# A change to a kernel

A Trainium2 kernel in raw Bass. Each change is traced through the code before it is run; then its result is given, and at the end why.

## The inputs

From the reference program:

~~~python
D_MODEL = 1024
BATCH = 1
SEQ = 512
DEPTH = 1
DEC_BATCH = 8
DEC_SEQ = 16
PAST_LEN = 256
CHUNK = 64
N_META = 16
META_CHUNK = -1
Q_BLOCK = 128
D_CONV = D_MODEL
CONV_W = 3
N_HEADS = 8
D_QK = 64
D_V = 2 * D_QK
D_ATTN = N_HEADS * D_V
PROJ_SIZES = (D_CONV, D_CONV, D_CONV, N_HEADS * 2 * D_QK, N_HEADS * 2 * D_QK, D_ATTN, D_MODEL, D_MODEL)
PROJ_SPLITS = (D_CONV, 2 * D_CONV, 3 * D_CONV, 3 * D_CONV + N_HEADS * 2 * D_QK, 3 * D_CONV + N_HEADS * 4 * D_QK, 3 * D_CONV + N_HEADS * 4 * D_QK + D_ATTN, 3 * D_CONV + N_HEADS * 4 * D_QK + D_ATTN + D_MODEL)
D_PROJ = 3 * D_CONV + N_HEADS * 4 * D_QK + D_ATTN + 2 * D_MODEL
N_GROUPS = 4
EXP_PER_GROUP = 8
N_EXPERTS = N_GROUPS * EXP_PER_GROUP
TOP_K_INNER = 2
D_EXPERT = D_MODEL // 4
ALPHA = (2.0 * DEPTH) ** 0.25
BETA = (8.0 * DEPTH) ** -0.25
LN_EPS = 1e-5
RMS_EPS = 1e-5
kernel_name = 'hybrid_conv_diffattn_hmoe_stream_step'
_drawn_inputs = setup_inputs
def setup_inputs(seed: int = 0) -> dict:
    key = jax.random.key(seed)
    ks = jax.random.split(key, 24)
    nrm = jax.random.normal
    f32 = jnp.float32
    return {
        'x_prompt': nrm(ks[0], (BATCH, SEQ, D_MODEL), f32),
        'x_sample': nrm(ks[1], (DEC_BATCH, DEC_SEQ, D_MODEL), f32),
        'cache_k': nrm(ks[2], (DEPTH, DEC_BATCH, N_META + PAST_LEN, N_HEADS, 2 * D_QK), f32),
        'cache_v': nrm(ks[3], (DEPTH, DEC_BATCH, N_META + PAST_LEN, N_HEADS, D_V), f32),
        'state_conv': nrm(ks[4], (DEPTH, DEC_BATCH, CONV_W - 1, D_CONV), f32),
        'meta_tokens': nrm(ks[5], (N_META, D_MODEL), f32),
        'w_in': nrm(ks[6], (DEPTH, D_MODEL, D_PROJ), f32) * D_MODEL ** -0.5,
        'conv_w': nrm(ks[7], (DEPTH, CONV_W, D_CONV), f32) * CONV_W ** -0.5,
        'lambda_qk': nrm(ks[8], (DEPTH, 4, D_QK), f32) * 0.1,
        'subln_g': 1.0 + 0.02 * nrm(ks[9], (DEPTH, D_V), f32),
        'w_branch': nrm(ks[10], (DEPTH, 2, D_CONV, D_MODEL), f32) * D_CONV ** -0.5,
        'w_out': nrm(ks[11], (DEPTH, D_MODEL, D_MODEL), f32) * (D_MODEL ** -0.5 * BETA),
        'ln1_g': 1.0 + 0.02 * nrm(ks[12], (DEPTH, D_MODEL), f32),
        'ln1_b': 0.02 * nrm(ks[13], (DEPTH, D_MODEL), f32),
        'w_group': nrm(ks[14], (DEPTH, D_MODEL, N_GROUPS), f32) * D_MODEL ** -0.5,
        'b_group': 0.01 * nrm(ks[15], (DEPTH, N_GROUPS), f32),
        'w_router': nrm(ks[16], (DEPTH, D_MODEL, N_EXPERTS), f32) * D_MODEL ** -0.5,
        'b_router': 0.01 * nrm(ks[17], (DEPTH, N_EXPERTS), f32),
        'w_gate_up': nrm(ks[18], (DEPTH, N_EXPERTS, D_MODEL, 2 * D_EXPERT), f32) * D_MODEL ** -0.5,
        'w_down': nrm(ks[19], (DEPTH, N_EXPERTS, D_EXPERT, D_MODEL), f32) * (D_EXPERT ** -0.5 * BETA),
        'ln2_g': 1.0 + 0.02 * nrm(ks[20], (DEPTH, D_MODEL), f32),
        'ln2_b': 0.02 * nrm(ks[21], (DEPTH, D_MODEL), f32),
    }
def setup_inputs(seed=0):
    import zlib
    import numpy as np
    out = dict(_drawn_inputs(seed))
    spreads = {}
    factors = {'subln_g': 6.148, 'b_group': 174.034, 'b_router': 8.0, 'ln2_g': 25.573, 'ln2_b': 23.831}
    for name, (base, spread) in spreads.items():
        noise = np.random.default_rng([zlib.crc32(name.encode()), seed]).standard_normal(out[name].shape)
        drawn = base * np.exp(spread * noise) if base else spread * noise
        out[name] = jnp.asarray(drawn.astype(out[name].dtype))
    for name, factor in factors.items():
        out[name] = (out[name] * factor).astype(out[name].dtype)
    return out
~~~

## The kernel

This version passes the check below. Parts that the changes do not touch are left out, as marked.

~~~python
from contextlib import ExitStack
import concourse.bass as bass
import numpy as np
from concourse import mybir
F32 = mybir.dt.float32
F32R = mybir.dt.float32r
U32 = mybir.dt.uint32
I32 = mybir.dt.int32
ALU = mybir.AluOpType
ACT = mybir.ActivationFunctionType
AX = mybir.AxisListType
P = 128
D = 1024
KT = D // P
META, SEQ, STREAMS, NEW, PAST = 16, 512, 8, 16, 256
# ... lines 16 to 20 left out
QB = SEQ // P
# ... lines 22 to 36 left out
COL = {"h": 0, "bg": D, "cg": 2 * D, "q": 3 * D, "k": 4 * D, "v": 5 * D, "gc": 6 * D, "ga": 7 * D}
UNITS = ["h", "cg", "bg", "gc", "ga", "k", "v", "q"]
NU = len(UNITS)
C_ID, C_SPREAD, C_MASK, C_UPPER = 0, 128, 384, 640
C_GROUP, C_EXPERT, C_BLOCK, C_FIRST, C_SIGN, C_TOKEN, C_COLUMN = 768, 800, 832, 848, 880, 881, 892
# ... lines 42 to 61 left out
def wait(eng, sem, value):
    if not isinstance(value, int) or value > 0:
        eng.wait_ge(sem, value)
# ... lines 65 to 68 left out
def project_and_attend(nc, d, keep):
    with ExitStack() as ctx:
        sb = lambda name, shape, dt=F32: ctx.enter_context(nc.sbuf_tensor(name, shape, dt))
        pb = lambda name, shape: ctx.enter_context(nc.psum_tensor(name, shape, F32))
        sem = lambda name: ctx.enter_context(nc.semaphore(name))
        yc, ya, const = keep["yc"], keep["ya"], keep["const"]
# ... lines 75 to 83 left out
        h_buf, u_buf, conv = (lo_place(*x) for x in (("h_buf", [P, T], F32, at), ("u_buf", [P, T], F32, at + T), ("conv", [P, TOK], F32, at + 2 * T)))
        u_hist = sb("u_hist", [P, STREAMS, NEW + 2])
        u_last = sb("u_last", [P, KT, 18])
        hist_T = sb("hist_T", [P, KT, 19])
        taps = hist_T[:, :, 16:19]
        gate = sb("gate", [P, 2, TOK])
        kT, vT, qT = sb("kT", [P, T]), sb("vT", [P, T]), sb("qT", [P, TOK])
        q_maps = sb("q_maps", [P, STREAMS, 32])
# ... lines 92 to 98 stand in the diff
        lam = sb("lam", [P, 8])
        lam_in, lam_tmp = sb("lam_in", [P, 256]), sb("lam_tmp", [P, 64])
        x_rows = [buf[:, 8 * n:8 * n + 8, :].rearrange("p a b -> p (a b)") for buf in (k_cache, v_cache) for n in range(2)]
        x_rows.append(kcT[:, 0:D])
        meta_rows = kcT[0:META, D:2 * D]
        state_rows = mixT[0:20, 0:2, :].rearrange("p a b -> p (a b)")
        last_rows = mixT[0:18, 0:2, :].rearrange("p a b -> p (a b)")
        gated = kT[:, 0:TOK]
        square, root, ones, eps, gain = sb("square", [P, TOK]), sb("root", [P, TOK]), sb("ones", [P, P]), sb("eps", [P, 1]), sb("gain", [P, 2])
# ... lines 108 to 114 stand in the diff
        names = ["ident_in", "const_in", "meta_in", "state_in", "ones_ready", "lam_in_sem", "lam_sums", "lam_exp",
                 "turned", "turned_hi", "turned_lo", "meta_turned", "meta_hi", "meta_lo", "state_turned", "hist_done", "split_hi", "split_lo", "half_done", "hist_ready",
# ... lines 117 to 123 stand in the diff
        gate_stored = [sem("a_gate_stored0"), sem("a_gate_stored1")]
        gate_in = [sem("a_gate_in0"), sem("a_gate_in1")]
        evicted = [sem("a_evicted0"), sem("a_evicted1")]
        scores = [s["scores0"], s["scores1"]]
        max_ready = [s["max_ready0"], s["max_ready1"]]
        exp_done = [s["exp_done0"], s["exp_done1"]]
        block = ctx.enter_context(nc.Block())
        fill_t = lambda i, n: 10 * i - 8 + n
        fill_o = lambda i, n: 7 * i - 7 + n
        rows_t = lambda i, n: n if isinstance(i, int) and i == 0 else fill_t(i, T_ROWS + n)
        fill_s = lambda i, n: 5 * (i - 1) + n
        T_SAMPLE, T_PROMPT, T_ROWS = 3, 4, 8
# ... lines 136 to 157 left out
        def _(sp):
            sp.dma_start(const[:, C_ID:C_ID + P], d["const"][:, C_ID:C_ID + P]).then_inc(s["ident_in"], 16)
            for b in range(TB):
                src = d["x_prompt"][0, P * b:P * (b + 1), :] if b < QB else d["x_sample"].rearrange("s q d -> (s q) d")
                sp.dma_start(x_rows[b], src).then_inc(x_in[b], 16)
# ... lines 163 to 166 left out
            def load_branch(br, m, par):
                n = BRANCH[br] + m
                view = d["w_branch"][0, br].rearrange("(k p) n -> p k n", p=P)
                src = view[:, :, P * m:P * m + P] if isinstance(m, int) else view[:, :, bass.ds(sp.snap(P * m), P)]
                gate_src = d["gates"][br, bass.ds(m if isinstance(m, int) else sp.snap(m), 1)].rearrange("a p t -> p (a t)")
                sp.wait_ge(s["split_lo"], n - 1)
                sp.dma_start(w_raw[:, par], src).then_inc(w_in_sem[par], 16)
# ... lines 174 to 180 left out
            def body(i, units, attend):
# ... lines 182 to 185 left out
                for u, name in enumerate(UNITS):
                    n = NU * i + u
                    src = w_view[:, :, bass.ds(sp.snap(i * P + COL[name]) if not isinstance(i, int) else i * P + COL[name], P)]
                    wait(sp, s["split_lo"], n - 1)
                    if attend or u > 0:
                        sp.dma_start(w_raw[:, u % 2], src).then_inc(w_in_sem[u % 2], 16)
                    if u == 6:
                        for name, buf, done in (("cache_k", k_cache, "k_cache_in"), ("cache_v", v_cache, "v_cache_in")):
# ... lines 194 to 196 left out
                            if isinstance(i, int) and i == 0:
                                sp.wait_ge(s["turned"], TB)
# ... lines 199 to 205 left out
            for k in range(2):
                sp.dma_start(keep["w_out_raw"][:, k], d["w_out"][0, P * k:P * (k + 1), :]).then_inc(keep["w_out_in"][k], 16)
        @block.gpsimd
        def _(g):
            g.wait_ge(x_in[TB - 1], 16)
            g.dma_start(const[:, P:C_COLUMN], d["const"][:, P:C_COLUMN]).then_inc(s["const_in"], 16)
            g.dma_start(lam_in[:], d["lambda_qk"].rearrange("l a b -> l (a b)").to_broadcast((P, 256))).then_inc(s["lam_in_sem"], 16)
        @block.tensor
        def _(pe):
            def turn_tile(b):
                pe.wait_ge(x_in[b], 16)
                wait(pe, s["turned_lo"], b - 1)
                for k in range(KT):
                    last = pe.transpose(bank_s[b % 2][:, P * k:P * (k + 1)], x_rows[b][:, P * k:P * (k + 1)], ident)
                last.then_inc(s["turned"], 1)
# ... lines 221 to 247 left out
            def unit(i, u, attend):
# ... lines 249 to 253 left out
                for half in range(2):
                    wait(pe, evicted[half], n)
# ... lines 256 to 306 left out
            def sample_scores(i):
                pe.wait_ge(s["q_maps_ready"], i)
                pe.wait_ge(s["t_free"], fill_t(i, 3))
                pe.wait_ge(s["o_free"], fill_o(i, 2) + 1)
                for g in range(2):
# ... lines 312 to 316 left out
                    pe.matmul(bank_s[g][:, 3 * P:4 * P], q_all, kT[:, META + SEQ:T], start=True, stop=True).then_inc(scores[g], 1)
            def sample_turn(i):
                pe.wait_ge(s["r_free"], 2 * i)
# ... lines 320 to 326 left out
            def sample_values(i):
                pe.wait_ge(s["v_cache_in"], 48 * i)
                pe.wait_ge(s["t_free"], fill_t(i, T_SAMPLE) + 1)
                pe.wait_ge(s["o_free"], fill_o(i, O_ROWS) + 1)
                for g in range(2):
                    cols = slice(P * g, P * (g + 1))
                    for t in range(OWN):
                        for j in range(4):
                            pe.matmul(bank_o[32 * j:32 * (j + 1), cols], probT[:, g, P * t + 32 * j:P * t + 32 * (j + 1)],
                                      v_cache[:, OWN * (4 * g + j) + t, :], start=(t == 0), stop=False)
                    pe.matmul(bank_o[:, cols], probT[:, g, 2 * P:3 * P], v_cache[:, 16, :], start=False, stop=False)
                    last = pe.matmul(bank_o[:, cols], probT[:, g, 3 * P:4 * P], v_rows[:, 4, :], start=False, stop=True)
                last.then_inc(s["o_full"], 1)
            def sample_merge(i):
                pe.wait_ge(s["o_free"], fill_o(i, O_SAMPLE) + 1)
                for g in range(2):
                    last = pe.matmul(bank_o[:, 0:P], o_rows[:, g, :], const[:, C_SPREAD + P * g:C_SPREAD + P * (g + 1)],
                                     start=(g == 0), stop=(g == 1))
                last.then_inc(s["o_full"], 1)
            def prompt_scores(i, b):
                for m in range(2):
                    wait(pe, exp_done[m], fill_s(i, 1 + b))
                    r = slice(64 * m, 64 * m + 64)
                    w = keys(b)
                    last = pe.matmul(bank_s[m][:, 0:min(w, 512)], qT[r, P * b:P * (b + 1)], kT[r, 0:min(w, 512)], start=True, stop=True)
                    if w > 512:
                        last = pe.matmul(bank_s[m][:, 512:w], qT[r, P * b:P * (b + 1)], kT[r, 512:w], start=True, stop=True)
                    last.then_inc(scores[m], 1)
# ... lines 355 to 367 stand in the diff
            def turn_rows(i, n):
                src, u = ((kT, 5), (vT, 6))[n]
                for half in range(2):
                    pe.wait_ge(evicted[half], NU * i + u + 1)
                wait(pe, s["t_free"], rows_t(i, n))
                for t in range(QB):
                    last = pe.transpose(bank_t[:, P * t:P * (t + 1)], src[:, META + P * t:META + P * (t + 1)], ident)
# ... lines 375 to 381 stand in the diff
                pe.matmul(bank_o[:], ones[:], square[:, 0:SEQ], start=True, stop=True).then_inc(s["o_full"], 1)
            def turn_last():
                pe.wait_ge(s["hist_ready"], KT)
                for half in range(2):
                    pe.wait_ge(evicted[half], NU * HEADS)
                    for k in range(4):
                        last = pe.transpose(bank_u[half][0:18, P * k:P * (k + 1)], u_last[:, 4 * half + k, :], ident)
# ... lines 389 to 428 left out
        def _(act):
            def split(i, u, pair=None):
                n = NU * i + u if pair is None else 2 * pair + u
                act.wait_ge(w_in_sem[u % 2], 16 * ((NU // 2) * i + u // 2 + 1 if pair is None else pair + 1))
                wait(act, s["half_done"], 2 * (n - 1))
                act.copy(w_hi[:, u % 2], w_raw[:, u % 2]).then_inc(s["split_hi"], 1)
            def take_tile(b):
                act.wait_ge(s["turned"], b + 1)
                act.copy(x_hi[:, :, META + P * b:META + P * (b + 1)], bank_s[b % 2][:].rearrange("p (k c) -> p k c", k=KT)).then_inc(s["turned_hi"], 1)
            def take_meta():
                act.wait_ge(s["meta_turned"], 1)
                act.copy(x_hi[:, :, 0:META], bank_t[:, 0:P].rearrange("p (k c) -> p k c", k=KT)).then_inc(s["meta_hi"], 1)
            for rows, src in ((slice(0, 16), d["state_conv"][0].rearrange("s j d -> (s j) d")), (slice(16, 19), d["conv_w"][0])):
                act.dma_start(state_rows[rows], src).then_inc(s["state_in"], 16)
# ... lines 443 to 450 left out
            act.copy(hist_T[:], bank_u[1][:, 0:20 * KT].rearrange("p (k c) -> p k c", k=KT)[:, :, 0:19]).then_inc(s["hist_done"], 1)
            take_tile(3)
            take_tile(4)
            def evict_half(i, u, half):
# ... lines 455 to 458 left out
                if name in ("gc", "ga") and half == 0:
                    wait(act, gate_stored[name == "ga"], 16 * i)
                if name == "h" and half == 0:
                    for x in range(2):
                        wait(act, evicted[x], NU * (i - 1) + 2)
                if name in ("k", "q") and half == 0 and not (isinstance(i, int) and i == 0):
                    act.wait_ge(s["scores1"], fill_s(i, 4) + 1)
                if name == "q" and half == 0:
                    wait(act, s["q_maps_ready"], i)
                act.wait_ge(s["half_done"], 2 * n + half + 1)
                src = bank_u[half][:, 0:hi - lo]
# ... lines 470 to 475 left out
                elif name == "q":
                    ins = act.copy(qT[:, lo - META:hi - META], src)
# ... lines 478 to 484 left out
            def take_cache_last(i, f):
                act.wait_ge(s["o_full"], fill_o(i, f // 2) + 1)
                act.copy(kcT[:, 4 * P * f:4 * P * (f + 1)], bank_o[:]).then_inc(s["o_free"], 1)
            def take_cache(i, f):
                act.wait_ge(s["t_full"], fill_t(i, f // 2) + 1)
                w = P * min(4, 17 - 4 * f)
                act.copy(kcT[:, 4 * P * f:4 * P * f + w], bank_t[:, 0:w]).then_inc(s["t_free"], 1)
            def take_probT(i):
                act.wait_ge(s["o_full"], fill_o(i, O_TURN) + 1)
                act.copy(probT[:, 1, :], bank_o[:]).then_inc(s["o_free"], 1)
            def exponent(i, n, w):
                for m in range(2):
                    act.wait_ge(max_ready[m], fill_s(i, n) + 1)
                    if n > 1:
                        act.wait_ge(s["mix_ready"], 4 * (i - 1) + n - 1)
                    act.activation(prob[:, m, 0:w], bank_s[m][:, 0:w], ACT.Exp, bias=neg_max[:, m:m + 1], scale=SCALE,
                                   accum_out=row_sum[:, m:m + 1]).then_inc(exp_done[m], 1)
# ... lines 502 to 508 stand in the diff
                act.activation(square[:, first:first + w], bank_o[:, 0:w], ACT.Square).then_inc(s["o_free"], 1)
            def take_rows(i, n):
                if n == 0:
                    wait(act, s["kv_stored"], 96 * i)
                rows = (k_rows, v_rows)[n]
                act.wait_ge(s["t_full"], rows_t(i, n) + 1)
                act.copy(rows[:, 0:QB, :], bank_t[:].rearrange("p (t c) -> p t c", c=P)).then_inc(s["t_free"], 1)
                act.wait_ge(s["r_full"], 2 * i + n + 1)
                act.copy(rows[:, 4, :], bank_r[:, 0:P])
                act.copy(rows[0:META, 5, :], bank_r[0:META, P:2 * P]).then_inc(s["r_free"], 1)
                act.wait_ge(s["t_free"], rows_t(i, n) + 1)
                act.wait_ge(s["r_free"], 2 * i + n + 1)
                which = "kv"[n]
                out = d["new_" + which + "_prompt"][0, 0, :, bass.ds(i, 1), :].rearrange("t a c -> t (a c)")
                act.dma_start(out[0:META, :], rows[0:META, 5, :]).then_inc(s["kv_stored"], 16)
                act.dma_start(out[META:META + SEQ, :].rearrange("(b p) c -> p b c", p=P), rows[:, 0:QB, :]).then_inc(s["kv_stored"], 16)
                out = d["new_" + which + "_sample"][0, :, :, bass.ds(i, 1), :].rearrange("s q a c -> (s q) (a c)")
                act.dma_start(out, rows[:, 4, :]).then_inc(s["kv_stored"], 16)
            def take_roots(i):
                act.wait_ge(s["o_full"], fill_o(i, O_NORM) + 1)
                if not (isinstance(i, int) and i == 1):
                    act.wait_ge(s["normed"], i - 1)
                act.activation(root[:, SEQ:TOK], bank_n, ACT.Sqrt, bias=eps[:, 0:1], scale=1.0 / P)
                act.activation(root[:, 0:SEQ], bank_o[:], ACT.Sqrt, bias=eps[:, 0:1], scale=1.0 / P).then_inc(s["o_free"], 1)
# ... lines 533 to 542 left out
            def split_conv():
# ... lines 544 to 546 left out
                for k in range(KT):
                    act.copy(x_hi[:, k, 0:TOK], yc[:, k]).then_inc(s["yc_hi_done"], 1)
            def split_head(k):
                act.wait_ge(s["normed"], k + 1)
                act.copy(ya_hi[:, k], ya[:, k]).then_inc(s["ya_hi_done"], 1)
            def open_gate(br, m, par):
                act.wait_ge(gate_in[par], 16 * (KT // 2 * br + 1) + (16 * (m // 2) if isinstance(m, int) else 8 * (m - par)))
                act.activation(gate[:, par, :], gate[:, par, :], ACT.Sigmoid).then_inc(s["gate_ready"], 1)
# ... lines 555 to 605 left out
            def second_branch(q, par, end):
# ... lines 607 to 612 left out
                act.wait_ge(s["merged_done"], m + 1)
                act.copy(one(x_hi, m), one(yc, m)).then_inc(s["merged_hi"], 1)
# ... lines 615 to 617 left out
        def _(v):
            def split(i, u, pair=None):
                n = NU * i + u if pair is None else 2 * pair + u
                v.wait_ge(s["split_hi"], n + 1)
                v.tensor_tensor(w_lo[:, u % 2], w_raw[:, u % 2], w_hi[:, u % 2].bitcast(F32), ALU.subtract).then_inc(s["split_lo"], 1)
            def take_tile(b):
                at = slice(META + P * b, META + P * (b + 1))
                v.wait_ge(s["turned_hi"], b + 1)
                v.tensor_tensor(x_lo[:, :, at], bank_s[b % 2][:].rearrange("p (k c) -> p k c", k=KT), x_hi[:, :, at].bitcast(F32),
                                ALU.subtract).then_inc(s["turned_lo"], 1)
            def take_meta():
                v.wait_ge(s["meta_hi"], 1)
                v.tensor_tensor(x_lo[:, :, 0:META], bank_t[:, 0:P].rearrange("p (k c) -> p k c", k=KT), x_hi[:, :, 0:META].bitcast(F32),
                                ALU.subtract).then_inc(s["meta_lo"], 1)
# ... lines 632 to 642 left out
            def prepare():
                v.tensor_scalar(gain[:, 1:2], gain[:, 0:1], 1.0 - LAM_INIT, None, ALU.mult)
                v.wait_ge(s["lam_in_sem"], 16)
                for x in range(2):
                    v.tensor_tensor_reduce(lam_tmp[:], lam_in[:, 128 * x:128 * x + 64], lam_in[:, 128 * x + 64:128 * x + 128],
                                           1.0, 0.0, ALU.mult, ALU.add, lam[:, x:x + 1])
                    v.drain()
                v.sem_inc(s["lam_sums"], 1)
                v.wait_ge(s["lam_exp"], 1)
                v.scalar_tensor_tensor(lam[:, 4:5], lam[:, 3:4], -LAM_INIT, lam[:, 2:3], ALU.add, ALU.subtract)
# ... lines 653 to 658 stand in the diff
                n = NU * i + 1
                for half in range(2):
                    lo, hi = HALF * half, HALF * (half + 1)
                    v.wait_ge(evicted[half], n)
                    v.wait_ge(s["half_done"], 2 * n + half + 1)
                    v.tensor_tensor(u_buf[:, lo:hi], bank_u[half][:, 0:HALF], h_buf[:, lo:hi], ALU.mult).then_inc(evicted[half], 1)
                v.drain()
                v.tensor_copy(u_hist[:, :, 2:NEW + 2], u_buf[:, META + SEQ:T].rearrange("p (s q) -> p s q", q=NEW))
                v.tensor_copy(u_hist[:, :, 0:2], hist_T[:, bass.ds(i, 1), 0:16].rearrange("p a (s j) -> p (a s) j", j=2))
                v.tensor_copy(u_last[:, bass.ds(i, 1), 0:2].rearrange("p a c -> p (a c)"), u_buf[:, META + SEQ - 2:META + SEQ])
                v.drain()
                v.tensor_copy(u_last[:, bass.ds(i, 1), 2:18].rearrange("p a (s j) -> p (a s) j", j=2), u_hist[:, :, NEW:NEW + 2]).then_inc(s["hist_ready"], 1)
                for t in (2, 1, 0):
                    tap = taps[:, bass.ds(i, 1), t:t + 1].rearrange("p a b -> p (a b)")
                    to = conv[:, SEQ:TOK].rearrange("p (s q) -> p s q", q=NEW)
                    prompt, sample = u_buf[:, META - 2 + t:META - 2 + t + SEQ], u_hist[:, :, t:t + NEW]
                    if t == 2:
                        v.tensor_scalar(conv[:, 0:SEQ], prompt, tap, None, ALU.mult)
                        v.tensor_scalar(to, sample, tap, None, ALU.mult)
                    else:
                        v.scalar_tensor_tensor(conv[:, 0:SEQ], prompt, tap, conv[:, 0:SEQ], ALU.mult, ALU.add)
                        v.scalar_tensor_tensor(to, sample, tap, to, ALU.mult, ALU.add)
                    v.drain()
            def evict_bg(i):
                n = NU * i + 2
                for half in range(2):
                    w = TOK // 2
                    v.wait_ge(s["half_done"], 2 * n + half + 1)
                    v.tensor_tensor(yc[:, bass.ds(i, 1), w * half:w * (half + 1)].rearrange("p a t -> p (a t)"),
                                    bank_u[half][:, 0:w], conv[:, w * half:w * (half + 1)], ALU.mult).then_inc(evicted[half], 1)
            def take_cache_last(i):
                for f in range(0, 5, 2):
                    v.wait_ge(s["t_full"], fill_t(i, f // 2) + 1)
                    w = P * min(4, 17 - 4 * f)
                    v.tensor_copy(kcT[:, 4 * P * f:4 * P * f + w], bank_t[:, 0:w]).then_inc(s["t_free"], 1)
            def take_cache(i):
                for f in (1, 3):
                    v.wait_ge(s["o_full"], fill_o(i, f // 2) + 1)
                    v.tensor_copy(kcT[:, 4 * P * f:4 * P * (f + 1)], bank_o[:]).then_inc(s["o_free"], 1)
            def maximum(i, n, w):
                for m in range(2):
                    v.wait_ge(scores[m], fill_s(i, n) + 1)
                    if n == 0:
                        v.tensor_tensor(bank_s[m][:, 2 * P:4 * P].rearrange("p (x c) -> p x c", x=2),
                                        bank_s[m][:, 2 * P:4 * P].rearrange("p (x c) -> p x c", x=2),
                                        const[:, C_MASK + P * m:C_MASK + P * (m + 1)].rearrange("p (x c) -> p x c", x=1).to_broadcast((P, 2, P)), ALU.add)
                    else:
                        v.memset(bank_s[m][0:CHUNK, w - CHUNK:w], MASKED)
                    v.drain()
                    v.tensor_reduce(neg_max[:, m:m + 1], bank_s[m][:, 0:w], AX.X, ALU.max)
                    v.drain()
                    v.tensor_scalar(neg_max[:, m:m + 1], neg_max[:, m:m + 1], -SCALE, None, ALU.mult).then_inc(max_ready[m], 1)
            def scale_rows(i):
# ... lines 712 to 714 left out
                v.drain()
                v.tensor_scalar(row_scale[:], row_scale[:], lam[:, 5:6], None, ALU.mult)
            def take_probT(i):
                v.wait_ge(s["t_full"], fill_t(i, T_SAMPLE) + 1)
                v.tensor_copy(probT[:, 0, :], bank_t[:]).then_inc(s["t_free"], 1)
            def take_rows(i):
                v.wait_ge(s["o_full"], fill_o(i, O_ROWS) + 1)
# ... lines 722 to 727 stand in the diff
                v.wait_ge(exp_done[1], fill_s(i, 1 + b) + 1)
                v.reciprocal(inv[:, 0:2], row_sum[:])
                v.drain()
                v.tensor_scalar(mix[:, b % 2, 0:w], prob[:, 0, 0:w], inv[:, 0:1], None, ALU.mult)
                v.tensor_scalar(inv[:, 2:3], inv[:, 1:2], lam[:, 4:5], None, ALU.mult)
                v.drain()
                v.scalar_tensor_tensor(mix[:, b % 2, 0:w], prob[:, 1, 0:w], inv[:, 2:3], mix[:, b % 2, 0:w], ALU.mult, ALU.add).then_inc(s["mix_ready"], 1)
            def norm(i):
# ... lines 736 to 739 left out
                v.scalar_tensor_tensor(y, y, gain[:, 1:2], root[:], ALU.mult, ALU.mult).then_inc(s["normed"], 1)
            def split_conv():
                for k in range(KT):
                    v.wait_ge(s["yc_hi_done"], k + 1)
                    v.tensor_tensor(x_lo[:, k, 0:TOK], yc[:, k], x_hi[:, k, 0:TOK].bitcast(F32), ALU.subtract).then_inc(s["yc_lo_done"], 1)
            def split_head(k):
                v.wait_ge(s["ya_hi_done"], k + 1)
                v.tensor_tensor(ya_lo[:, k], ya[:, k], ya_hi[:, k].bitcast(F32), ALU.subtract).then_inc(s["ya_lo_done"], 1)
            def evict_branch(br, m, par):
                n = BRANCH[br] + m
                v.wait_ge(s["gate_ready"], KT * br + m + 1)
                for half in range(2):
# ... lines 752 to 754 left out
                    v.tensor_tensor(to, bank_u[half][:, 0:TOK // 2], gate[:, par, cols], ALU.mult).then_inc(evicted[half], 1)
            def norm_and_evict(i):
                n = BRANCH[0] + NU - 1
                v.wait_ge(s["o_free"], fill_o(i, O_NORM) + 2)
                for half in range(2):
                    cols = slice(TOK // 2 * half, TOK // 2 * (half + 1))
                    v.reciprocal(root[:, cols], root[:, cols])
                    v.wait_ge(s["gate_ready"], NU)
                    v.wait_ge(s["half_done"], 2 * n + half + 1)
                    v.tensor_tensor(one(yc, NU - 1, cols), bank_u[half][:, 0:TOK // 2], gate[:, (NU - 1) % 2, cols], ALU.mult).then_inc(evicted[half], 1)
                y = ya[:, HEADS - 1, :]
                v.drain()
                v.scalar_tensor_tensor(y, y, gain[:, 1:2], root[:], ALU.mult, ALU.mult).then_inc(s["normed"], 1)
# ... lines 768 to 775 left out
            def body(i, units, attend):
                for u in range(NU):
# ... lines 778 to 794 left out
                        evict_branch(0, u, u % 2)
                    if attend:
                        if u == 0:
                            if units:
                                take_cache(i)
                            else:
                                split_conv()
                            maximum(i, 0, 4 * P)
# ... lines 803 to 812 stand in the diff
                    if not units:
                        for k in {3: (0,), 4: (1,), 5: (2, 3), 6: (4, 5), 7: (6,)}.get(u, ()):
                            split_head(k)
                    if attend and u == 5 and not (isinstance(i, int) and i == 1):
                        norm(i - 1)
                if units:
                    lay_out_q(i)
            def second_branch(q, par, end):
# ... lines 821 to 827 left out
                v.tensor_tensor(one(yc, m), gated, one(yc, m), ALU.add).then_inc(s["merged_done"], 1)
                v.wait_ge(s["merged_hi"], m + 1)
                v.tensor_tensor(one(x_lo, m), one(yc, m), one(x_hi, m).bitcast(F32), ALU.subtract)
            turns(v, body, second_branch)
def route(nc, d, keep):
    with ExitStack() as ctx:
        sb = lambda name, shape, dt=F32: ctx.enter_context(nc.sbuf_tensor(name, shape, dt))
        sem = lambda name: keep["sem"]("r_" + name)
        m_hi, m_lo, const, h = keep["x_hi"], keep["x_lo"], keep["const"], keep["h"]
        eid, hot, over, expd, weights, soft = keep["eid"], keep["hot"], keep["over"], keep["expd"], keep["weights"], keep["soft"]
        ident = const[:, C_ID:C_ID + P]
# ... lines 839 to 851 left out
        masked, both = sb("masked", [P, EXPERTS]), sb("both", [P, TB, EXPERTS])
# ... lines 853 to 861 left out
        bank = [[ps(0), ps(1)], [ps(6), ps(5)]]
# ... lines 863 to 874 left out
        def sync(sp):
# ... lines 876 to 879 left out
            sp.dma_start(column[:], d["const"][:, C_COLUMN:C_END]).then_inc(small_in, 16)
# ... lines 881 to 891 left out
            for b in range(2, TB):
                src = d["x_prompt"][0, P * b:P * (b + 1), :] if b < QB else d["x_sample"].rearrange("s q d -> (s q) d")
                sp.wait_ge(taken, b - 1)
                sp.dma_start(x_rows[:, b % 2], src).then_inc(x_loaded[b % 2], 16)
# ... lines 896 to 903 left out
        def tensor(pe):
            def out_rows(b):
                wait(pe, taken, b - 1)
# ... lines 907 to 917 left out
            def turn_h(b):
                wait(pe, h_taken, 2 * b)
# ... lines 920 to 969 left out
        def scalar(act):
            for k in range(KT):
                act.wait_ge(w_loaded[k], 16)
                act.copy(w_hi[:, k], w_raw[k]).then_inc(split_hi, 1)
            up_raw, down_raw, (up_hi, _), (down_hi, _) = keep["up_raw"][0], keep["down_raw"][0], keep["up_parts"], keep["down_parts"]
            def split_up(x):
                act.copy(up_hi[:, 2 * x:2 * x + 2, :], up_raw[:, 2 * x:2 * x + 2, :]).then_inc(keep["up_hi_done"], 1)
            act.wait_ge(consts_done, 1)
            for b in range(TB):
# ... lines 979 to 985 left out
                for half in range(2):
                    act.wait_ge(h_turned, 2 * b + half + 1)
                    wait(act, logits_done, b)
                    act.copy(hT[:, 4 * half:4 * half + 4, :], bank_h[half][:].rearrange("p (k c) -> p k c", k=4)).then_inc(h_taken, 1)
# ... lines 990 to 992 left out
            for x in range(2):
                act.copy(down_hi[:, 0, x, :], down_raw[:, x, :]).then_inc(keep["down_hi_done"], 1)
# ... lines 995 to 1023 left out
        def vector(v):
            for k in range(KT):
                v.wait_ge(split_hi, k + 1)
                v.tensor_tensor(w_lo[:, k], w_raw[k], w_hi[:, k].bitcast(F32), ALU.subtract).then_inc(split_lo, 1)
# ... lines 1028 to 1035 left out
            def norm(b):
# ... lines 1037 to 1053 left out
                for cols in halves:
                    v.scalar_tensor_tensor(h[:, b, cols], p[:, cols], scratch[:, 1:2], ln_b[:, cols], ALU.mult, ALU.add).then_inc(h_ready, 1)
            def pick(b):
                v.wait_ge(logits_done, b + 1)
                v.tensor_tensor(group8[:, 0:GROUPS], tile_logits(b)[:, 0:GROUPS], b_router[:, 0:GROUPS], ALU.add)
                v.tensor_tensor(logits[:], tile_logits(b)[:, GROUPS:GROUPS + EXPERTS], b_router[:, GROUPS:GROUPS + EXPERTS], ALU.add).then_inc(logits_taken, 1)
# ... lines 1060 to 1074 left out
                v.tensor_tensor(shifted[:, b, 4:5], top8[:, 1:2], top8[:, 0:1], ALU.subtract).then_inc(shifted_ready, 1)
# ... lines 1076 to 1081 left out
                v.tensor_tensor(both[:, b, :], hot[:, 0, b, :], hot[:, 1, b, :], ALU.add).then_inc(both_ready, 1)
# ... lines 1083 to 1114 left out
            v.tensor_tensor(weights[:, 1, :], weights[:, 0, :], expd[:, :, 4], ALU.mult).then_inc(weights_ready, 1)
# ... lines 1116 to 1118 left out
            v.scalar_tensor_tensor(token[:, 0:EXPERTS], bank_table[:, EXPERTS:2 * EXPERTS], -1.0, empty[:, EXPERTS:2 * EXPERTS], ALU.add, ALU.add).then_inc(token_ready, 1)
# ... lines 1120 to 1129 left out
            for x in range(3):
                t = slice(2 * x, 2 * x + 2)
                v.wait_ge(keep["up_hi_done"], x + 1)
                v.tensor_tensor(up_lo[:, t, :], keep["up_raw"][0][:, t, :], up_hi[:, t, :].bitcast(F32), ALU.subtract).then_inc(keep["up_lo_done"], 1)
        return {"sync": sync, "tensor": tensor, "scalar": scalar, "gpsimd": gpsimd, "vector": vector}
def run_experts(nc, d, keep):
    with ExitStack() as ctx:
        sb = lambda name, shape, dt=F32: ctx.enter_context(nc.sbuf_tensor(name, shape, dt))
        sem = lambda name: keep["sem"]("e_" + name)
        const, eid = keep["const"], keep["eid"]
        ident = const[:, C_ID:C_ID + P]
# ... lines 1141 to 1188 left out
        def sync(sp):
            def body(j, n, par, first, left):
# ... lines 1191 to 1200 left out
                wait(sp, up_lo_done, 4 * j - 4)
                sp.dma_start(up_raw[par][:].rearrange("p (a b) n -> p a (b n)", b=2), up).then_inc(up_in[par], 16)
                wait(sp, down_lo_done, 2 * j - 2)
# ... lines 1204 to 1210 left out
        def gpsimd(g):
            def gather(j):
                wait(g, x_turned, 2 * (j - 1))
# ... lines 1214 to 1233 left out
        def tensor(pe):
            def turn_rows(j, n, par):
                pe.wait_ge(rows_in[par], 16 * (n + 1))
                for half in range(2):
                    wait(pe, x_lo_done, 2 * j - 1 + half)
# ... lines 1239 to 1242 left out
            def gate_up(j, par):
                pe.wait_ge(x_lo_done, 2 * j + 2)
                wait(pe, act_done, j - 1)
# ... lines 1246 to 1253 left out
            def turn_act(j):
                pe.wait_ge(act_done, j + 1)
                wait(pe, a_lo_done, j)
# ... lines 1257 to 1259 left out
            def down(j, par):
                pe.wait_ge(a_lo_done, j + 1)
                wait(pe, y_taken, j)
# ... lines 1263 to 1294 left out
        def scalar(act):
            def split_up(j, n, par, parts=range(4)):
                act.wait_ge(up_in[par], 16 * (n + 1))
                for x in parts:
                    wait(act, up_used, 4 * j - 3 + x)
                    act.copy(up_hi[:, 2 * x:2 * x + 2, :], up_raw[par][:, 2 * x:2 * x + 2, :]).then_inc(up_hi_done, 1)
            def split_down(j, n, par):
                act.wait_ge(down_in[par], 16 * (n + 1))
                for x in range(2):
                    wait(act, down_used, 2 * j - 3 + x)
                    act.copy(down_hi[:, par, x, :], down_raw[par][:, x, :]).then_inc(down_hi_done, 1)
            def take_rows(j, par):
                for half in range(2):
                    act.wait_ge(x_turned, 2 * j + half + 1)
                    act.copy(xT_hi[:, par, 4 * half:4 * half + 4, :], bank_x[half][:].rearrange("p (k c) -> p k c", k=4)).then_inc(x_hi_done, 1)
            def store(j, par, n):
                act.wait_ge(down_used, 2 * j + 2)
                wait(act, y_stored[par], 16 * n)
                act.copy(y_rows[:, par, :], bank_d[:]).then_inc(y_taken, 1)
            def body(j, n, par, first, left):
# ... lines 1315 to 1319 left out
                wait(act, act_done, j)
# ... lines 1321 to 1328 left out
                act.copy(aT_hi[:], bank_a[:, 0:2 * P].rearrange("p (k c) -> p k c", k=2)).then_inc(a_hi_done, 1)
# ... lines 1330 to 1337 left out
        def vector(v):
            def split_up(j, par, parts=range(4)):
                for x in parts:
                    v.wait_ge(up_hi_done, 4 * j + x + 1)
                    s = slice(2 * x, 2 * x + 2)
                    v.tensor_tensor(up_lo[:, s, :], up_raw[par][:, s, :], up_hi[:, s, :].bitcast(F32), ALU.subtract).then_inc(up_lo_done, 1)
            def take_rows(j, par):
                for half in range(2):
                    v.wait_ge(x_hi_done, 2 * j + half + 1)
                    s = slice(4 * half, 4 * half + 4)
                    v.tensor_tensor(xT_lo[:, par, s, :], bank_x[half][:].rearrange("p (k c) -> p k c", k=4), xT_hi[:, par, s, :].bitcast(F32),
                                    ALU.subtract).then_inc(x_lo_done, 1)
            def body(j, n, par, first, left):
                for x in range(2):
                    v.wait_ge(down_hi_done, 2 * j + x + 1)
                    v.tensor_tensor(down_lo[:, par, x, :], down_raw[par][:, x, :], down_hi[:, par, x, :].bitcast(F32), ALU.subtract).then_inc(down_lo_done, 1)
# ... lines 1354 to 1356 left out
                wait(v, a_turned, j)
                v.tensor_tensor(act_rows[:], silu[:], bank_g[par][:, DE:2 * DE], ALU.mult).then_inc(act_done, 1)
# ... lines 1359 to 1363 left out
                v.tensor_tensor(aT_lo[:], bank_a[:, 0:2 * P].rearrange("p (k c) -> p k c", k=2), aT_hi[:].bitcast(F32), ALU.subtract).then_inc(a_lo_done, 1)
# ... lines 1365 to 1428 left out
def combine(nc, d, keep):
    with ExitStack() as ctx:
        sb = lambda name, shape, dt=F32: ctx.enter_context(nc.sbuf_tensor(name, shape, dt))
# ... lines 1432 to 1476 left out
        def gpsimd(g):
            g.wait_ge(small_in, 32)
            for b in range(LAST):
                y = picked[:, b, 0, :]
                g.wait_ge(rescaled, b + 1)
                g.tensor_tensor(y, y, ln_b, ALU.add).then_inc(y_ready, 1)
        def vector(v):
# ... lines 1484 to 1490 left out
            def center(b):
                y = picked[:, b, 0, :]
                if b < LAST:
                    v.scalar_tensor_tensor(y, bank_y[b % 4], mv[:, b, 0:1], ln_g, ALU.subtract, ALU.mult).then_inc(taken, 1)
# ... lines 1495 to 1502 left out
                else:
                    for cols in halves:
                        v.scalar_tensor_tensor(y[:, cols], y[:, cols], scratch[:, b, 1:2], ln_b[:, cols], ALU.mult, ALU.add).then_inc(last_ready, 1)
# ... lines 1506 to 1510 left out
def program(nc, d):
    with ExitStack() as ctx:
        sb = lambda name, shape, dt=F32: ctx.enter_context(nc.sbuf_tensor(name, shape, dt))
        x_place = slab(nc, ctx, "x_slab", 2 * KT * T)
        x_hi, x_lo = x_place("x_hi", [P, KT, T], F32R, 0), x_place("x_lo", [P, KT, T], F32R, KT * T)
        keep = {"x_hi": x_hi, "x_lo": x_lo, "const": sb("const_sb", [P, C_COLUMN]), "yc": sb("yc", [P, KT, TOK]), "ya": sb("ya", [P, KT, TOK]),
                "weights": sb("weights", [P, 2, TB]), "soft": sb("soft", [P, 3, TB]), "expd": sb("expd", [P, TB, 8]), "eid": sb("eid", [1, SPARE + 1], I32),
                "choice": sb("choice", [P, BLOCKS], U32), "token": sb("token", [P, BLOCKS], U32)}
# ... lines 1519 to 1522 left out
        sem = lambda name: ctx.enter_context(nc.semaphore(name))
        keep["w_out_raw"] = sb("w_out_raw", [P, 2, D])
# ... lines 1525 to 1529 left out
        keep.update(ln2_g=free[:, 0:D], ln2_b=free[:, D:2 * D], ln2_in=sem("ln2_in"))
        late = free[:, 3 * D:5 * D]
        small = sb("small2", [P, TB * 18 + 1])
        keep.update(diag=late[:, 0:2 * TB * P].rearrange("p (b n c) -> p b n c", b=TB, n=2), diag_alpha=late[:, 2 * TB * P:2 * TB * P + P],
                    diag_ready=sem("diag_ready"), spare_counted=sem("spare_counted"), sem=sem,
                    stats2=small[:, 0:12 * TB].rearrange("p (b x) -> p b x", b=TB), mv2=small[:, 12 * TB:14 * TB].rearrange("p (b x) -> p b x", b=TB),
                    scratch2=small[:, 14 * TB:18 * TB].rearrange("p (b x) -> p b x", b=TB), eps2=small[:, 18 * TB:18 * TB + 1])
# ... lines 1537 to 1593 left out
~~~

## The check

Each version is built for the chip and then run in the instruction-level simulator with its race detector on. The run must end, and the outputs must be finite and agree with the reference within bounds. A version can fail by a data race, a semaphore race, a deadlock, NaN or inf, wrong values, a read of memory that it has not written, or a refusal by the build. The simulator fills memory that was never written with NaN and refuses most reads of bytes that still belong to an earlier tile.

## Change 1, to the kernel above

~~~diff
--- before.py
+++ after.py
@@ -92,7 +92,8 @@
         k_rows, v_rows = sb("k_rows", [P, 6, P]), sb("v_rows", [P, 6, P])
         prob = sb("prob", [P, 2, META + SEQ])
         mix = sb("mix", [P, 2, META + SEQ])
-        mixT, mixT_meta = keep["w_out_raw"][:].rearrange("p a b -> p (a b)").rearrange("p (t q) -> p t q", t=QB), sb("mixT_meta", [META, SEQ])
+        mixT, mixT_meta = keep["w_out_raw"][:].rearrange("p a b -> p (a b)").rearrange("p (t q) -> p t q", t=QB), sb("mixT_meta", [96, SEQ], F32R)
+        v_meta, meta_mask = sb("v_meta", [96, P], F32R), sb("meta_mask", [P, 1])
         o_rows, row_scale = sb("o_rows", [P, 2, P]), sb("row_scale", [P, 2])
         neg_max, row_sum = sb("neg_max", [P, 2]), sb("row_sum", [P, 2])
         inv = sb("inv", [P, 4])
@@ -108,7 +109,7 @@
         bank_u = [pb("bank_u0", [P, 512]), pb("bank_u1", [P, 512])]
         bank_s = [pb("bank_s0", [P, 1024]), pb("bank_s1", [P, 1024])]
         bank_t, bank_o = pb("bank_t", [P, 512]), pb("bank_o", [P, 512])
-        meta_T = [bank_t[0:META, 384:512]] * (QB - 1) + [bank_s[0][0:META, 768:896]]
+        meta_T = [bank_t[0:32, 384:512]] * (QB - 1) + [bank_s[0][0:32, 768:896]]
         bank_r = bank_s[1][:, 640:896]
         bank_n = bank_s[0][:, 640:768]
         ident = const[:, C_ID:C_ID + P]
@@ -117,7 +118,7 @@
                  "k_cache_in", "v_cache_in", "t_full", "t_free", "o_full", "o_free", "r_full", "r_free",
                  "max_ready0", "max_ready1", "exp_done0", "exp_done1", "scores0", "scores1", "mix_ready",
                  "q_maps_ready", "kv_stored", "last_stored", "last_turned", "rows_copied",
-                 "yc_hi_done", "yc_lo_done", "ya_hi_done", "ya_lo_done", "normed", "gate_ready", "merged_done", "merged_hi"]
+                 "yc_hi_done", "yc_lo_done", "ya_hi_done", "ya_lo_done", "normed", "gate_ready", "merged_done", "merged_hi", "mix_meta_hi", "mix_meta_lo", "v_meta_done"]
         s = {n: sem("a_" + n) for n in names}
         x_in = [sem(f"a_x_in{b}") for b in range(TB)]
         w_in_sem = [sem("a_w_in0"), sem("a_w_in1")]
@@ -355,13 +356,16 @@
             def prompt_turn(i, b):
                 pe.wait_ge(s["mix_ready"], 4 * (i - 1) + b + 1)
                 pe.wait_ge(s["t_free"], fill_t(i, T_PROMPT + b))
+                wait(pe, s["mix_meta_lo"], 4 * (i - 1) + b)
                 for t in range(b + 1):
                     last = pe.transpose(bank_t[:, P * t:P * (t + 1)], mix[:, b % 2, META + P * t:META + P * (t + 1)], ident)
-                pe.transpose(meta_T[b], mix[:, b % 2, 0:META], ident).then_inc(s["t_full"], 1)
+                pe.transpose(meta_T[b], mix[:, b % 2, 0:32], ident).then_inc(s["t_full"], 1)
             def prompt_values(i):
                 pe.wait_ge(s["t_free"], fill_t(i, T_PROMPT + QB - 1) + 1)
+                pe.wait_ge(s["mix_meta_lo"], 4 * i)
                 pe.wait_ge(s["o_free"], fill_o(i, O_PROMPT) + 1)
-                pe.matmul(bank_o[:], v_rows[0:META, 5, :], mixT_meta[:], start=True, stop=False)
+                pe.wait_ge(s["v_meta_done"], i)
+                pe.matmul(bank_o[:], v_meta[:], mixT_meta[:], start=True, stop=False)
                 for t in range(QB):
                     last = pe.matmul(bank_o[:, P * t:SEQ], v_rows[:, t, :], mixT[:, t, P * t:SEQ], start=False, stop=(t == QB - 1))
                 last.then_inc(s["o_full"], 1)
@@ -375,7 +379,7 @@
                 last.then_inc(s["t_full"], 1)
                 wait(pe, s["r_free"], 2 * i + n)
                 pe.transpose(bank_r[:, 0:P], src[:, META + SEQ:T], ident)
-                pe.transpose(bank_r[0:META, P:2 * P], src[:, 0:META], ident).then_inc(s["r_full"], 1)
+                pe.transpose(bank_r[0:32, P:2 * P], src[:, 0:32], ident).then_inc(s["r_full"], 1)
             def sum_squares(i):
                 pe.wait_ge(s["o_free"], fill_o(i, O_NORM) + 1)
                 pe.matmul(bank_n, ones[:], square[:, SEQ:TOK], start=True, stop=True)
@@ -502,7 +506,9 @@
             def take_turned(i, b):
                 act.wait_ge(s["t_full"], fill_t(i, T_PROMPT + b) + 1)
                 act.copy(mixT[:, 0:b + 1, P * b:P * (b + 1)], bank_t[:, 0:P * (b + 1)].rearrange("p (t q) -> p t q", q=P))
-                act.copy(mixT_meta[:, P * b:P * (b + 1)], meta_T[b]).then_inc(s["t_free"], 1)
+                cols = slice(P * b, P * (b + 1))
+                act.copy(mixT_meta[0:32, cols], meta_T[b]).then_inc(s["mix_meta_hi"], 1)
+                act.copy(mixT_meta[64:96, cols], meta_T[b]).then_inc(s["t_free"], 1)
             def take_output(i, n, first, w):
                 act.wait_ge(s["o_full"], fill_o(i, n) + 1)
                 act.copy(ya[:, bass.ds(i - 1, 1), first:first + w].rearrange("p a t -> p (a t)"), bank_o[:, 0:w])
@@ -653,6 +659,7 @@
                 v.drain()
                 v.wait_ge(s["const_in"], 16)
                 v.tensor_scalar(lam[:, 6:7], lam[:, 4:5], -1.0, None, ALU.add)
+                v.tensor_scalar(meta_mask[:], const[:, C_SIGN:C_SIGN + 1], -1.0, 1.0, ALU.mult, ALU.add)
                 v.drain()
                 v.tensor_scalar(lam[:, 5:6], lam[:, 6:7], const[:, C_SIGN:C_SIGN + 1], 1.0, ALU.mult, ALU.add)
             def evict_cg(i):
@@ -722,6 +729,19 @@
                 for g in range(2):
                     last = v.tensor_scalar(o_rows[:, g, :], bank_o[:, P * g:P * (g + 1)], row_scale[:, g:g + 1], None, ALU.mult)
                 last.then_inc(s["o_free"], 1)
+            def take_v_meta(i):
+                v.wait_ge(s["r_full"], 2 * i + 2)
+                turned = bank_r[0:32, P:2 * P]
+                for x in range(2):
+                    v.tensor_scalar(v_meta[32 * x:32 * (x + 1), :], turned, meta_mask[0:32, :], None, ALU.mult)
+                v.drain()
+                v.scalar_tensor_tensor(v_meta[64:96, :], turned, meta_mask[0:32, :], v_meta[0:32, :].bitcast(F32),
+                                       ALU.mult, ALU.subtract).then_inc(s["v_meta_done"], 1)
+            def take_turned(i, b):
+                v.wait_ge(s["mix_meta_hi"], 4 * (i - 1) + b + 1)
+                cols = slice(P * b, P * (b + 1))
+                v.tensor_tensor(mixT_meta[32:64, cols], meta_T[b], mixT_meta[0:32, cols].bitcast(F32),
+                                ALU.subtract).then_inc(s["mix_meta_lo"], 1)
             def combine_maps(i, b):
                 w = keys(b)
                 v.wait_ge(exp_done[0], fill_s(i, 1 + b) + 1)
@@ -803,10 +823,13 @@
                             if not units:
                                 evict_branch(0, 0, 0)
                             scale_rows(i)
+                            take_v_meta(i - 1)
                         if u == 1:
                             take_probT(i)
                         if u == 2:
                             take_rows(i)
+                        if 2 <= u <= 5:
+                            take_turned(i, u - 2)
                         if 1 <= u <= 4:
                             maximum(i, u, keys(u - 1))
                             combine_maps(i, u - 1)
~~~

### Trace

1. The hunks in order.
   - Buffers: `mixT_meta` grows from 16 to 96 partitions and becomes F32R. `v_meta` [96,128] F32R and `meta_mask` [128,1] are new.
   - `meta_T` goes from 16 to 32 rows: bank_t columns 384:512 for b=0..2, `bank_s[0]` columns 768:896 for b=3.
   - Three semaphores: `mix_meta_hi`, `mix_meta_lo`, `v_meta_done`.
   - PE: `prompt_turn` gains a wait and turns 32 columns of mix. `prompt_values` gains two waits and a 96-row F32R product. `turn_rows` turns 32 columns into `bank_r`.
   - ACT: `take_turned` makes two meta copies, to partitions 0:32 and 64:96.
   - DVE: `meta_mask` is computed, `take_v_meta` and `take_turned` are added, and calls are placed at u=0 and u=2..5.

2. Space and operands. `mixT_meta` still takes 2048 bytes per partition. `v_meta` adds 512 and `meta_mask` 4, so growth is small. Partition starts are 0, 32 and 64. Both product operands are F32R, and K=96 starts at partition 0. The fp32 transposes write 32 rows of fp32 PSUM. No operand is out of place.

3. Are all 96 rows written before the product? Rows 0:32 and 64:96 of `mixT_meta` come from ACT, rows 32:64 from DVE, in 128-column slices for b=0..3. `v_meta` rows 0:32 and 32:64 come from the loop over x, and 64:96 from `scalar_tensor_tensor`. The sources exist: `mix[:, b % 2, 0:32]` lies within the 144 columns of the narrowest block (META + 128), and `src[:, 0:32]` is the evicted kT or vT. All are filled.

4. Is the arithmetic right? The row blocks give v_hi·m_hi, v_hi·m_lo and v_lo·m_hi, the usual split. Rows 16:32 of each block are real tokens, so they must be masked. `meta_mask` is 1 − sign. The `lam[:, 5:6]` line makes a row factor of 1 where sign is 0 and −lambda where it is 1, and `q_maps` holds 32 columns per stream, two maps of 16. Signs therefore read as 0 for the first 16 of each 32 rows, and the mask clears rows 16:32. The constant's own table is left out. Values agree on this reading.

5. Counts for `v_meta_done`. Body i=1 calls `take_v_meta(0)`, which waits `r_full` ≥ 2, posted by `turn_rows(0, 1)`. It posts 1, and `prompt_values(1)` waits 1. At i=4, `r_full` ≥ 8 and done = 4; at i=8, 16 and 8. The counts match.

6. Could `take_v_meta` meet ACT's reads of `bank_r`, which `r_full` alone allows? It follows `maximum(i, 0, 4 * P)`, which waits for `sample_scores(i)`. That waits `t_free` ≥ 10i−5 and an `o_free` count covering the cache takes of head i; among these, ACT's come after `take_rows(i-1, 1)` if ACT's body keeps the natural order. That order is left out, so nothing is charged here. PE's later `bank_r` writes need evictions by DVE at u=1 and u=2, after `take_v_meta` in DVE's program. The scores of block 3 also follow later maxima.

7. May `v_meta` be rewritten while the preceding head's product reads it? The scores of head i are PE work after `prompt_values(i-1)`, and MATMULs complete in program order, so DVE's wait on scores covers it.

8. Counts for the meta pair. At i=1, b=0: ACT posts `mix_meta_hi` 1, DVE waits 1 and posts `mix_meta_lo` 1. `prompt_turn(1, 1)` waits 1. At b=3 DVE waits 4, and `prompt_values(1)` waits 4. For i=8, b=3 the values are 32 and 32. So PE cannot overwrite `meta_T` in bank_t before DVE has read it. The later `turn_rows` lacks the wait, but block 3's meta lies in `bank_s[0]`, and bank_t's earlier metas are covered by `prompt_turn`.

9. Can the DVE waits block a cycle? At u=2 DVE waits for ACT's `take_turned(i, 0)`, which needs `prompt_turn(i, 0)`, which needs `mix_ready` 4(i−1)+1, posted at u=1. Thus no cycle closes here if ACT takes block 0 before `exponent(i, 2)`. ACT's and PE's body order is left out, so no cycle is shown.

10. What does ACT do between `mix_meta_hi` and the end of `take_turned`? The lines are
   `act.copy(mixT_meta[0:32, cols], meta_T[b]).then_inc(s["mix_meta_hi"], 1)`
   `act.copy(mixT_meta[64:96, cols], meta_T[b]).then_inc(s["t_free"], 1)`.
   DVE has
   `v.wait_ge(s["mix_meta_hi"], 4 * (i - 1) + b + 1)`
   and then a `tensor_tensor` whose first input is `meta_T[b]`.
   The increment fires when the first copy completes. ACT's next instruction, with no wait in front, reads `meta_T[b]` again. DVE is released by the same increment and reads the same 32 partitions and 128 columns.

11. Does a line order these two reads? DVE waits neither `t_free` nor anything posted by the second copy, and ACT waits nothing from DVE before it. For i=1, b=0 both reads hit partitions 0:32 of bank_t, columns 384:512. For b=3 both hit the second bank of `bank_s[0]`. The pair recurs for every head and block.

12. Are two reads harmless? The Trainium skill on PSUM says ScalarE and VectorE may not access one bank in the same quadrant at once, reads against reads included: the hardware raises a collision and does not arbitrate, and readers can get wrong data. Here quadrant and bank coincide. The older hi/lo pair in `take_tile` differs: after posting `turned_hi`, ACT's next tile uses the other of the two `bank_s` tensors.

13. Could timing separate them? If DVE is already waiting, its read starts just after the post, while ACT's copy of 128 columns runs. DVE reaches `take_turned` after the preceding unit's work, which may be early or late, so overlap is not certain on each trip. Over many trips it is likely, and no order exists in any case.

14. Forecast. The `v_meta` path, coverage and counts hold on the printed lines; a deadlock rests on unseen order. The unordered ACT and DVE reads of `meta_T[b]` in one PSUM bank and quadrant stand as the fault, expected as a bank conflict. The remaining doubt is whether the check counts two reads as one.

Verdict before the run: it fails with a data race (chance of passing: 30 in 100).

### Result

The version failed with a data race.

~~~text
PsumBankConflict: PSUM bank conflict (core 0): DVE READ(bank_t) and the earlier Activation READ(bank_t) both use PSUM bank 6, partitions 0-31, and nothing orders them: the earlier instruction is Activation instruction #63 and engine DVE is only synchronized with Activation instructions through #62.
Prior Instruction I-3072 : ACT TensorCopy out=[dt.float32r@mixT_meta_set+32768:[[512, 32], [1, 128]]] in=[dt.float32@bank_t_set+384:[[512, 32], [1, 128]]]  update:S[a_t_free]++1
Current Instruction I-3905 : DVE TensorTensor wait:S[a_mix_meta_hi]>=1 out=[dt.float32r@mixT_meta_set+16384:[[512, 32], [1, 128]]] in=[dt.float32@bank_t_set+384:[[512, 32], [1, 128]], dt.float32@mixT_meta_set:[[512, 32], [1, 128]]] op=AluOpType.subtract  update:S[a_mix_meta_lo]++1
~~~

## Trying a fix

Steps 10 and 11 found this. Activation #63 is the copy to `mixT_meta[64:96, cols]`; `a_mix_meta_hi>=1` synchronizes DVE only through #62, so both read bank 6, partitions 0-31. `mix_meta_hi` must follow ACT's last read; swapping the copies supplies that for every block.

~~~diff
--- before.py
+++ after.py
@@ -508,6 +508,6 @@
                 act.copy(mixT[:, 0:b + 1, P * b:P * (b + 1)], bank_t[:, 0:P * (b + 1)].rearrange("p (t q) -> p t q", q=P))
                 cols = slice(P * b, P * (b + 1))
+                act.copy(mixT_meta[64:96, cols], meta_T[b]).then_inc(s["t_free"], 1)
                 act.copy(mixT_meta[0:32, cols], meta_T[b]).then_inc(s["mix_meta_hi"], 1)
-                act.copy(mixT_meta[64:96, cols], meta_T[b]).then_inc(s["t_free"], 1)
             def take_output(i, n, first, w):
                 act.wait_ge(s["o_full"], fill_o(i, n) + 1)
~~~

DVE now starts after both ACT reads. `t_free` comes before the last ACT read, but `prompt_turn` and `prompt_values` also wait for `mix_meta_lo`, which follows it; `turn_rows` writes `bank_t`, while block 3 reads `bank_s[0]`. Counts and space stay unchanged. The failed run reached DVE's block 0 read, so no cycle stopped it there. Remaining doubts are the later blocks, the `bank_r` reads and the mask values, which rest partly on lines left out. Chance of passing: 80 in 100.

The patched version passed the check.

The run confirms that the swapped copies suffice for every head and block that it simulated; the patched version was not run on a chip. The patch cures the fault: only the order of the two copies differs, and no part of the change is taken back.

## Why change 1 failed

The deciding rule is in the message and in the Trainium skill's PSUM page: two engines may not access one bank and quadrant at once, two reads included.

In the kernel before the change only ACT read `meta_T[b]`, and `t_free` followed that read. By the skill page a chip raises `PSUM_COLLISION` and readers can get wrong data whenever the reads overlap; not run on a chip.

The trace in hindsight. Steps 10 to 12 decided it.

The doubt left in step 14, whether two reads count as a conflict, is settled: the message lists READ against READ. Step 13's likelihood of overlap was a guess, and the checker needs only the missing order.

Steps 6, 7 and 9 rested in part on left-out lines or body order, and step 4 on the left-out constant table. The patched version keeps the mask, the call places and the `r_full` wait in `take_v_meta`. Its pass shows that in the simulator the values agree, no cycle closes, and the `bank_r` reads of step 6 raise no fault for any head. It does not show which left-out line orders those reads.

To carry over. When a second engine is given a read of a PSUM tile, check every access of the first engine to that bank and quadrant, reads included. Each must be ordered against the new read: either the new read waits for a post that does not come before that access completes, or that access waits for the new read.
